# A change to a kernel

A Trainium2 kernel in Tile. Each change is traced through the code before it is run; then its result is given, and at the end why.

## The inputs

From the reference program:

~~~python
D_MODEL = 1024
BATCH = 1
SEQ = 256
DEPTH = 2
DEC_BATCH = 1
DEC_SEQ = 64
PAST_LEN = 256
CHUNK = 64
HEAD_DIM = 64
A_HEADS = D_MODEL // (2 * HEAD_DIM)
B_HEADS = D_MODEL // (2 * HEAD_DIM)
A_WIDTH = A_HEADS * HEAD_DIM
B_WIDTH = B_HEADS * HEAD_DIM
MIX_WIDTH = A_WIDTH + B_WIDTH
A_PAST_CHUNKS = 8
A_PAST = A_PAST_CHUNKS * CHUNK
A_BAND = A_PAST + CHUNK
REL_CLIP = 128
N_REL = 2 * REL_CLIP + 1
IDX_HEADS = 8
IDX_DIM = 64
TOPK_MAX = 256
Q_BLOCK = CHUNK
ROPE_THETA = 10000.0
D_FF = 4 * D_MODEL
LN_EPS = 1e-5
DN_ALPHA = (2 * DEPTH) ** 0.25
DN_BETA = (8 * DEPTH) ** -0.25
IN_SIZES = (A_WIDTH, A_WIDTH, A_WIDTH, B_WIDTH, B_WIDTH, B_WIDTH, IDX_HEADS * IDX_DIM, IDX_DIM, IDX_HEADS)
IN_WIDTH = 3 * A_WIDTH + 3 * B_WIDTH + IDX_HEADS * IDX_DIM + IDX_DIM + IDX_HEADS
kernel_name = 'hybrid_chunkband_dsa_streaming_encoder_step'
_drawn_inputs = setup_inputs
def setup_inputs(seed: int = 0) -> dict:
    key = jax.random.key(seed)
    ks = jax.random.split(key, 20)
    f32 = jnp.float32
    a_keep = min(A_PAST, PAST_LEN)
    x_prompt = jax.random.normal(ks[0], (BATCH, SEQ, D_MODEL), f32)
    x_sample = jax.random.normal(ks[1], (DEC_BATCH, DEC_SEQ, D_MODEL), f32)
    cache_a_k = jax.random.normal(ks[2], (DEPTH, DEC_BATCH, a_keep, A_HEADS, HEAD_DIM), f32)
    cache_a_v = jax.random.normal(ks[3], (DEPTH, DEC_BATCH, a_keep, A_HEADS, HEAD_DIM), f32) * DN_BETA
    cache_b_k = jax.random.normal(ks[4], (DEPTH, DEC_BATCH, PAST_LEN, B_HEADS, HEAD_DIM), f32)
    cache_b_v = jax.random.normal(ks[5], (DEPTH, DEC_BATCH, PAST_LEN, B_HEADS, HEAD_DIM), f32) * DN_BETA
    cache_b_kidx = jax.random.normal(ks[6], (DEPTH, DEC_BATCH, PAST_LEN, IDX_DIM), f32)
    v_a0 = 2 * A_WIDTH
    v_b0 = 3 * A_WIDTH + 2 * B_WIDTH
    col_scale = jnp.ones((IN_WIDTH,), f32).at[v_a0:v_a0 + A_WIDTH].set(DN_BETA).at[v_b0:v_b0 + B_WIDTH].set(DN_BETA)
    w_in = jax.random.normal(ks[7], (DEPTH, D_MODEL, IN_WIDTH), f32) * D_MODEL ** -0.5 * col_scale
    rel_bias = jax.random.normal(ks[8], (DEPTH, A_HEADS, N_REL), f32) * 0.5
    w_out = jax.random.normal(ks[9], (DEPTH, MIX_WIDTH, D_MODEL), f32) * MIX_WIDTH ** -0.5 * DN_BETA
    ln1_g = 1.0 + 0.05 * jax.random.normal(ks[10], (DEPTH, D_MODEL), f32)
    ln1_b = 0.02 * jax.random.normal(ks[11], (DEPTH, D_MODEL), f32)
    w_up = jax.random.normal(ks[12], (DEPTH, D_MODEL, D_FF), f32) * D_MODEL ** -0.5 * DN_BETA
    w_down = jax.random.normal(ks[13], (DEPTH, D_FF, D_MODEL), f32) * D_FF ** -0.5 * DN_BETA
    ln2_g = 1.0 + 0.05 * jax.random.normal(ks[14], (DEPTH, D_MODEL), f32)
    ln2_b = 0.02 * jax.random.normal(ks[15], (DEPTH, D_MODEL), f32)
    return {'x_prompt': x_prompt, 'x_sample': x_sample,
            'cache_a_k': cache_a_k, 'cache_a_v': cache_a_v,
            'cache_b_k': cache_b_k, 'cache_b_v': cache_b_v, 'cache_b_kidx': cache_b_kidx,
            'w_in': w_in, 'rel_bias': rel_bias, 'w_out': w_out,
            'ln1_g': ln1_g, 'ln1_b': ln1_b, 'w_up': w_up, 'w_down': w_down,
            'ln2_g': ln2_g, 'ln2_b': ln2_b}
def setup_inputs(seed=0):
    import zlib
    import numpy as np
    out = dict(_drawn_inputs(seed))
    spreads = {}
    factors = {'cache_a_k': 4.623, 'cache_a_v': 3.633, 'rel_bias': 4.458}
    for name, (base, spread) in spreads.items():
        noise = np.random.default_rng([zlib.crc32(name.encode()), seed]).standard_normal(out[name].shape)
        drawn = base * np.exp(spread * noise) if base else spread * noise
        out[name] = __import__('jax').numpy.asarray(drawn.astype(out[name].dtype))
    for name, factor in factors.items():
        out[name] = (out[name] * factor).astype(out[name].dtype)
    return out
~~~

## The kernel

This version passes the check below.

~~~python
from contextlib import ExitStack
from functools import partial
import numpy as np
import concourse.bass as bass
import concourse.tile as tile
from concourse import mybir
from concourse._compat import with_exitstack
from concourse.masks import make_identity
F32 = mybir.dt.float32
F32R = mybir.dt.float32r
AF = mybir.ActivationFunctionType
ALU = mybir.AluOpType
P = 128
DEPTH = 2
D = 1024
KD = D // P
TP = 256
TS = 64
T = TP + TS
TX = T + 2
HD = 64
NPAIR = 4
NKEY = 320
PAST = 256
DFF = 4096
NF = DFF // P
ALPHA = (2 * DEPTH) ** 0.25
EPS = 1e-5
WI_SCALE = float(np.float32((8 * 64) ** -0.5))
NEG = -1.0e30
TAKEN = -3.0e38
BARRED = -1.0e38
N_UNIT = 67
N_DIST = 447
AHEAD = 4
N_DEFER = 8
N_OUTER = 2
W_IN_ORDER = (
    [("qi", j) for j in range(4)]
    + [("va", j) for j in range(3)]
    + [(n, j) for j in range(3) for n in ("qa", "ka")]
    + [(n, j) for j in range(3) for n in ("kb", "qb", "vb")]
    + [("kb", 3), ("qb", 3), ("qa", 3), ("ka", 3), ("vb", 3), ("va", 3)]
)
W_IN_AT = {"qa": 0, "ka": 512, "va": 1024, "qb": 1536, "kb": 2048, "vb": 2560, "qi": 3072}
KI_AT = 3584
N_IN = 1 + len(W_IN_ORDER)
LAYER_UNITS = N_IN + 8 + 32 + 32
OUT_K_ORDER = [0, 1, 2, 4, 5, 6, 7, 3]
NEXT = 3 * 0.136
@with_exitstack
def encoder_step(ctx: ExitStack, tc: tile.TileContext, a: dict):
    nc = tc.nc
    ctx.enter_context(tc.manual_schedule())
    const = ctx.enter_context(tc.tile_pool(name="const", bufs=1))
    sb = ctx.enter_context(tc.tile_pool(name="sb", bufs=1))
    ps = ctx.enter_context(tc.tile_pool(name="ps", bufs=1, space=bass.MemoryType.PSUM))
    def ct(shape, name, dt=F32):
        return const.tile(shape, dt, name=name, tag=name)
    uid = [0]
    def st(shape, tag, bufs, dt=F32):
        uid[0] += 1
        return sb.tile(shape, dt, name=f"{tag}_{uid[0]}", tag=tag, bufs=bufs)
    def acc(tag, bufs):
        uid[0] += 1
        return ps.tile([P, 512], F32, name=f"{tag}_{uid[0]}", tag=tag, bufs=bufs)
    def main_acc():
        return acc("mm", 5)
    def side_acc():
        return acc("at", 3)
    def unit(dt=F32, w=T):
        return st([P, 3 * P], "u", N_UNIT, dt)[:, :w]
    def temp(tag, bufs):
        return st([P, T], tag, bufs)
    clock = [0.0]
    agenda = []
    def later(dt, fn, *args):
        agenda.append((clock[0] + dt, len(agenda), fn, args))
    def advance(dt):
        clock[0] += dt
        while agenda:
            i = min(range(len(agenda)), key=lambda i: agenda[i][0])
            if agenda[i][0] > clock[0]:
                break
            _, _, fn, args = agenda.pop(i)
            fn(*args)
    def flush():
        while agenda:
            advance(NEXT)
    units = []
    for l in range(DEPTH):
        units.append((l, None))
        units += [(l, c) for c in range(LAYER_UNITS - 1)]
    raw = {}
    split = {}
    at = {"raw": 0, "split": 0}
    def load_raw(i):
        l, c = units[i]
        if c is None:
            t = st([P, 2, KD, P], "raw", 2)
            nc.sync.dma_start(t[:, 0, :, :72], a["w_ki"][l])
            raw[i] = t[:, 0, :, :72]
        elif c % 2 == 0:
            t = st([P, 2, KD, P], "raw", 2)
            if i == 1:
                nc.sync.dma_start(t[:, 0], a["w_all"][l, 0, :, 0])
                nc.sync.dma_start(t[:, 1], a["w_all"][l, 0, :, 1])
            else:
                nc.sync.dma_start(t, a["w_all"][l, c // 2])
            raw[i] = t[:, 0]
            raw[i + 1] = t[:, 1]
    def need_raw(upto):
        while at["raw"] <= min(upto, len(units) - 1):
            load_raw(at["raw"])
            at["raw"] += 1
    def prefetch(upto):
        while at["split"] <= min(upto, len(units) - 1):
            i = at["split"]
            need_raw(i)
            w = raw.pop(i)
            n = w.shape[2]
            hi = st([P, KD, P], "wh", 5, F32R)[:, :, :n]
            lo = st([P, KD, P], "wl", 5, F32R)[:, :, :n]
            nc.scalar.activation(hi, w, AF.Copy)
            nc.vector.tensor_tensor(lo, w, hi.bitcast(F32), op=ALU.subtract)
            split[i] = (hi, lo)
            at["split"] += 1
            if units[i][1] is None or units[i][1] % 2:
                need_raw(i + 3)
    def mm3(out, i, k, xh, xl, first, last):
        hi, lo = split[i]
        nc.tensor.matmul(out, hi[:, k], xh, start=first, stop=False)
        nc.tensor.matmul(out, hi[:, k], xl, start=False, stop=False)
        nc.tensor.matmul(out, lo[:, k], xh, start=False, stop=last)
        advance(NEXT)
    x = ct([P, KD, T], "x")
    rh = ct([P, KD, TX], "rh", F32R)
    rl = ct([P, KD, TX], "rl", F32R)
    ident = ct([P, P], "ident")
    mean_w = ct([P, P], "mean_w")
    eps = ct([P, 1], "eps")
    rope = ct([P, 4, T], "rope")
    ln = ct([P, DEPTH, 4, KD], "ln")
    xs = [(unit(F32R), unit(F32R)) for _ in range(KD)]
    for g in range(4):
        nc.sync.dma_start(x[:, 2 * g:2 * g + 2], a["xT"][:, 2 * g:2 * g + 2])
        if g == 0:
            need_raw(0)
    need_raw(2)
    for k in range(KD):
        if k == 1:
            prefetch(0)
        nc.scalar.activation(xs[k][0], x[:, k], AF.Copy)
        nc.vector.tensor_tensor(xs[k][1], x[:, k], xs[k][0].bitcast(F32), op=ALU.subtract)
    make_identity(nc, ident)
    nc.gpsimd.memset(mean_w, 1.0 / D)
    nc.gpsimd.memset(eps, EPS)
    nc.sync.dma_start(rope, a["rope"])
    nc.sync.dma_start(ln, a["ln"])
    stats = []
    def project(i, defer, use):
        prefetch(i + AHEAD)
        n = split[i][0].shape[2]
        p = main_acc()
        for k in range(KD):
            if defer:
                mm3(p[:n, :TX], i, k, rh[:, k], rl[:, k], k == 0, k == KD - 1)
            else:
                mm3(p[:n, :T], i, k, xs[k][0], xs[k][1], k == 0, k == KD - 1)
        def settle():
            if not stats:
                later(NEXT, settle)
                return
            mu, rstd = stats
            c, u = st([P, 2], "c", 6), temp("z", 3)[:n]
            nc.vector.tensor_copy(c[:n], p[:n, T:TX])
            nc.vector.scalar_tensor_tensor(u, mu[:n], c[:n, 0:1], p[:n, :T], op0=ALU.mult, op1=ALU.add)
            nc.vector.tensor_tensor(u, u, rstd[:n], op=ALU.mult)
            later(NEXT, use, (u, c[:n, 1:2]))
        if defer:
            settle()
        else:
            use((p[:n, :T], None))
    def evacuate(dst, src, scale=1.0):
        s, b = src
        if b is None:
            nc.scalar.activation(dst, s, AF.Copy, scale=scale)
        else:
            nc.scalar.activation(dst, s, AF.Identity, bias=b, scale=scale)
    def swap(dst, src):
        for q in range(4):
            nc.scalar.activation(dst[32 * q:32 * q + 32], src[32 * (q ^ 1):32 * (q ^ 1) + 32], AF.Copy)
    def rotate(t, f, sw, c):
        nc.vector.tensor_tensor(t, f, rope[:, c], op=ALU.mult)
        nc.vector.tensor_tensor(sw, sw, rope[:, c + 1], op=ALU.mult)
        nc.vector.tensor_tensor(t, t, sw, op=ALU.add)
    def roped(t, src, c, out, then):
        f, sw = unit(), unit()
        evacuate(f, src)
        swap(sw, f)
        def turn():
            rotate(t, f, sw, c)
            if out is not None:
                nc.sync.dma_start(out, t)
            then()
        later(2.4, turn)
    def value(v, src, out, then):
        f = unit()
        evacuate(f, src)
        nc.sync.dma_start(out, f)
        def turn():
            pt = side_acc()
            for c, n in ((0, P), (1, P), (2, TS)):
                nc.tensor.transpose(pt[:n, c * P:(c + 1) * P], f[:, c * P:c * P + n], ident)
            nc.scalar.activation(v[:, 0:2], pt[:, 0:2 * P].rearrange("p (c d) -> p c d", c=2), AF.Copy)
            nc.scalar.activation(v[:TS, 2], pt[:TS, 2 * P:3 * P], AF.Copy)
            then()
        later(1.6, turn)
    def bias_tiles(l, j):
        e = a["rel"]
        bp, bs = [unit(w=3 * P) for _ in range(2)], unit()
        for h in range(2):
            off = e.offset + (l * 8 + 2 * j + h) * N_DIST
            for dst, at0, n, m in ((bp[h][:, 0:P], 192, P, P), (bp[h][:, P:], 64, P, 2 * P),
                                   (bs[64 * h:64 * h + 64], 0, TS, NKEY)):
                nc.sync.dma_start(dst, bass.AP(tensor=e.tensor, offset=off + at0, ap=[[1, n], [1, m]]))
            nc.gpsimd.memset(bp[h][64:P, 64:P], NEG)
            nc.gpsimd.memset(bp[h][64:P, 5 * 64:6 * 64], NEG)
        return bp, bs
    class Pair:
        def __init__(self, l, br, j, add):
            self.q, self.k, self.v = unit(), unit(), unit(w=3 * P).rearrange("p (c d) -> p c d", c=3)
            self.o = unit(F32R), unit(F32R)
            self.flip = br == "a"
            self.add = add
            self.kc, self.vc = unit(w=PAST), unit(w=PAST).rearrange("p (c d) -> p c d", c=2)
            nc.sync.dma_start(self.kc, a["kc" + br][l, j])
            nc.sync.dma_start(self.vc, a["vc" + br][l, j])
            self.cols = (slice(192, T), slice(64, 192), slice(0, 64)) if self.flip else (
                slice(0, P), slice(P, 2 * P), slice(TP, T))
            self.have = set()
            self.done = False
        def got(self, what):
            self.have.add(what)
            if what in "qk" and {"q", "k"} <= self.have:
                later(NEXT, self.scores)
            if {"v", "p"} <= self.have:
                later(1.4, self.output)
        def scores(self):
            if not self.add:
                later(NEXT, self.scores)
                return
            q, k = self.q, self.k
            t0, t1, ts = self.cols
            banks = [side_acc() for _ in range(3)]
            for h in range(2):
                r = slice(64 * h, 64 * h + 64)
                nc.tensor.matmul(banks[h][:, 0:P], q[r, t0], k[r, 0:P], start=True, stop=True)
                nc.tensor.matmul(banks[h][:, P:3 * P], q[r, t1], k[r, 0:2 * P], start=True, stop=True)
            for h in range(2):
                r = slice(64 * h, 64 * h + 64)
                nc.tensor.matmul(banks[2][r, 0:PAST], q[r, ts], self.kc[r], start=True, stop=True)
                nc.tensor.matmul(banks[2][r, PAST:NKEY], q[r, ts], k[r, TP:T], start=True, stop=True)
            later(NEXT, self.peaks, banks)
        def peaks(self, banks):
            add_p, add_s = self.add
            self.sp = [unit(w=3 * P) for _ in range(2)]
            self.ss = unit()
            self.mx, self.sums = st([P, 5], "mx", 3), st([P, 5], "sums", 3)
            self.parts = []
            for h in range(2):
                for c0, c1 in ((0, P), (P, 3 * P)):
                    self.parts.append((self.sp[h][:, c0:c1], banks[h][:, c0:c1], add_p[h][:, c0:c1]))
            self.parts.append((self.ss, banks[2][:, :NKEY], add_s))
            for i, (dst, s, add) in enumerate(self.parts):
                nc.vector.tensor_tensor_reduce(dst, s, add, scale=1.0, scalar=-3.0e38, op0=ALU.add, op1=ALU.max,
                                               accum_out=self.mx[:, i:i + 1])
            nc.vector.tensor_scalar(self.mx, self.mx, -1.0, None, op0=ALU.mult)
            later(1.2, self.exps)
        def exps(self):
            for i, (p, _, _) in enumerate(self.parts):
                nc.scalar.activation(p, p, AF.Exp, bias=self.mx[:, i:i + 1], scale=1.0,
                                     accum_out=self.sums[:, i:i + 1])
            later(2.4, self.normalise)
        def normalise(self):
            nc.vector.reciprocal(self.sums, self.sums)
            for i, (p, _, _) in enumerate(self.parts):
                nc.vector.tensor_scalar(p, p, self.sums[:, i:i + 1], None, op0=ALU.mult)
            later(1.2, self.turn)
        def turn(self):
            self.pt = []
            for h, p in enumerate((*self.sp, self.ss)):
                t = side_acc()
                pt = unit(w=3 * P)
                for c, n in ((0, P), (1, P), (2, P if h < 2 else TS)):
                    nc.tensor.transpose(t[:n, c * P:(c + 1) * P], p[:, c * P:c * P + n], ident)
                if h == 0:
                    nc.scalar.activation(pt, t[:, :3 * P], AF.Copy)
                elif h == 1:
                    nc.vector.tensor_copy(pt, t[:, :3 * P])
                else:
                    nc.scalar.activation(pt[:, :2 * P], t[:, :2 * P], AF.Copy)
                    nc.scalar.activation(pt[:TS, 2 * P:], t[:TS, 2 * P:3 * P], AF.Copy)
                self.pt.append(pt)
            self.got("p")
        def output(self):
            t0, t1, ts = self.cols
            v, vc, pt, p = self.v, self.vc, self.pt, side_acc()
            for h in range(2):
                r = slice(64 * h, 64 * h + 64)
                nc.tensor.matmul(p[r, t0], v[:, 0, r], pt[h][:, 0:P], start=True, stop=True)
                nc.tensor.matmul(p[r, t1], v[:, 0, r], pt[h][:, P:2 * P], start=True, stop=False)
                nc.tensor.matmul(p[r, t1], v[:, 1, r], pt[h][:, 2 * P:3 * P], start=False, stop=True)
                for c in range(2):
                    nc.tensor.matmul(p[r, ts], vc[:, c, r], pt[2][:, c * P + 64 * h:c * P + 64 * h + 64],
                                     start=c == 0, stop=False)
                nc.tensor.matmul(p[r, ts], v[:TS, 2, r], pt[2][:TS, 2 * P + 64 * h:2 * P + 64 * h + 64],
                                 start=False, stop=True)
            later(NEXT, self.finish, p)
        def finish(self, p):
            pv = p[:, T - 1::-1] if self.flip else p[:, :T]
            nc.scalar.activation(self.o[0], pv, AF.Copy)
            nc.vector.tensor_tensor(self.o[1], pv, self.o[0].bitcast(F32), op=ALU.subtract)
            self.done = True
    class Index:
        def __init__(self, l):
            self.l = l
            self.q = [unit() for _ in range(4)]
            self.kx = unit(w=PAST)
            nc.sync.dma_start(self.kx, a["kidx"][l])
            self.mask = []
        def keys(self, src):
            self.kw, self.kd, self.sw, self.k = unit(), unit(), unit(), unit()
            evacuate(self.kw[:72], src)
            for h in range(2):
                nc.scalar.activation(self.kd[64 * h:64 * h + 64], self.kw[0:64], AF.Copy)
            swap(self.sw, self.kd)
            later(2.8, self.turn)
        def turn(self):
            kw = self.kw
            rotate(self.k, self.kd, self.sw, 0)
            nc.sync.dma_start(a["o_ki"][self.l], self.k[0:64])
            pw = side_acc()
            i8 = ident[64:72, 64:72]
            for c in range(2):
                nc.tensor.matmul(pw[:, 8 * c:8 * c + 8], kw[64:72, c * P:(c + 1) * P], i8, start=True, stop=True)
            for c in range(2):
                nc.tensor.matmul(pw[64 * c:64 * c + 64, 16:24], kw[64:72, TP:T], i8, start=True, stop=True)
            self.w = st([P, 24], "wi", 1)
            nc.vector.tensor_scalar(self.w, pw[:, 0:24], WI_SCALE, None, op0=ALU.mult)
            self.sp, self.ss = unit(w=3 * P), unit()
            self.cuts = ((self.sp, 0, P), (self.sp, P, 3 * P), (self.ss, 0, NKEY))
        def got(self, j):
            later(0.8, self.dots, 2 * j)
            later(2.4, self.dots, 2 * j + 1)
        def dots(self, h):
            q, k, r = self.q[h // 2], self.k, slice(64 * (h % 2), 64 * (h % 2) + 64)
            p1, p2 = side_acc(), side_acc()
            nc.tensor.matmul(p1[:, 0:P], q[r, 0:P], k[r, 0:P], start=True, stop=True)
            nc.tensor.matmul(p1[:, P:3 * P], q[r, P:2 * P], k[r, 0:2 * P], start=True, stop=True)
            for c in range(2):
                nc.tensor.matmul(p2[64 * c:64 * c + 64, 0:PAST], q[r, TP:T], self.kx[r], start=True, stop=True)
                nc.tensor.matmul(p2[64 * c:64 * c + 64, PAST:NKEY], q[r, TP:T], k[r, TP:T], start=True, stop=True)
            later(NEXT, self.clip, h, p1, p2)
        def clip(self, h, p1, p2):
            rp, rs = unit(w=3 * P), unit()
            nc.scalar.activation(rp, p1[:, 0:3 * P], AF.Relu)
            nc.scalar.activation(rs, p2[:, 0:NKEY], AF.Relu)
            later(0.8, self.weigh, h, rp, rs)
        def weigh(self, h, rp, rs):
            for i, (sc, c0, c1) in enumerate(self.cuts):
                w = self.w[:, 8 * i + h:8 * i + h + 1]
                r = (rp, rp, rs)[i][:, c0:c1]
                if h == 0:
                    nc.vector.tensor_scalar(sc[:, c0:c1], r, w, None, op0=ALU.mult)
                else:
                    nc.vector.scalar_tensor_tensor(sc[:, c0:c1], r, w, sc[:, c0:c1], op0=ALU.mult, op1=ALU.add)
            if h == 7:
                nc.vector.memset(self.sp[0:64, 64:P], BARRED)
                nc.vector.memset(self.sp[0:64, 5 * 64:6 * 64], BARRED)
                later(NEXT, self.pick, 0)
        def pick(self, n):
            now = [c for c, rounds in zip(self.cuts, (8, 8, 10)) if n < rounds]
            tops = [st([P, 8], "m8", 4) for _ in now]
            for m8, (sc, c0, c1) in zip(tops, now):
                nc.vector.max(m8, sc[:, c0:c1])
            for m8, (sc, c0, c1) in zip(tops, now):
                nc.vector.match_replace(out=sc[:, c0:c1], in_to_replace=m8, in_values=sc[:, c0:c1], imm_value=TAKEN)
            if n < 9:
                later(2.4, self.pick, n + 1)
                return
            for sc in (self.sp, self.ss):
                nc.vector.tensor_scalar(sc, sc, -2.0e38, NEG, op0=ALU.is_gt, op1=ALU.mult)
            self.mask += [(self.sp, self.sp), self.ss]
    class Norm:
        def __init__(self, l, which, ahead):
            self.g, self.b = ln[:, l, 2 * which], ln[:, l, 2 * which + 1]
            self.ahead = ahead
            self.s1, self.s2 = temp("s1", 1), temp("s2", 1)
            self.left = KD
            if ahead:
                gb = ln[:, l, 2 * which:2 * which + 2].rearrange("p a k -> p k a")
                nc.scalar.activation(rh[:, :, T:TX], gb, AF.Copy)
                nc.vector.tensor_tensor(rl[:, :, T:TX], gb, rh[:, :, T:TX].bitcast(F32), op=ALU.subtract)
        def add(self, m, psum):
            r = x[:, m]
            nc.vector.scalar_tensor_tensor(r, r, ALPHA, psum, op0=ALU.mult, op1=ALU.add)
            if self.ahead:
                nc.scalar.activation(rh[:, m, :T], r, AF.Copy, scale=self.g[:, m:m + 1])
            sq = self.s2 if self.left == KD else temp("sq", 2)
            nc.scalar.activation(sq, r, AF.Square)
            later(NEXT, self.sum, m, sq)
        def sum(self, m, sq):
            r = x[:, m]
            if self.ahead:
                nc.vector.scalar_tensor_tensor(rl[:, m, :T], r, self.g[:, m:m + 1], rh[:, m, :T].bitcast(F32),
                                               op0=ALU.mult, op1=ALU.subtract)
            if self.left == KD:
                nc.vector.tensor_copy(self.s1, r)
            else:
                nc.vector.tensor_tensor(self.s1, self.s1, r, op=ALU.add)
                nc.vector.tensor_tensor(self.s2, self.s2, sq, op=ALU.add)
            self.left -= 1
            if not self.left:
                later(2.0 if self.ahead else 0, self.measure)
        def measure(self):
            pm, pe = side_acc(), side_acc()
            nc.tensor.matmul(pm[:, :T], mean_w, self.s1, start=True, stop=True)
            nc.tensor.matmul(pe[:, :T], mean_w, self.s2, start=True, stop=True)
            self.mu, self.rstd = temp("mu", 1), temp("rstd", 1)
            nc.scalar.activation(self.rstd, pm[:, :T], AF.Square)
            nc.scalar.activation(self.mu, pm[:, :T], AF.Copy, scale=-1.0)
            nc.vector.tensor_tensor(self.rstd, pe[:, :T], self.rstd, op=ALU.subtract)
            nc.scalar.activation(self.rstd, self.rstd, AF.Sqrt, bias=eps, scale=1.0)
            nc.vector.reciprocal(self.rstd, self.rstd)
            stats[:] = [self.mu, self.rstd]
        def apply(self, k, to=None):
            r = x[:, k]
            nc.vector.tensor_tensor(r, r, self.mu, op=ALU.add)
            nc.vector.tensor_tensor(r, r, self.rstd, op=ALU.mult)
            if to is not None:
                nc.scalar.activation(to[0], r, AF.Identity, bias=self.b[:, k:k + 1], scale=self.g[:, k:k + 1])
                later(0.8, self.rest, k, to)
            else:
                self.rest(k, None)
        def rest(self, k, to):
            r = x[:, k]
            nc.vector.tensor_scalar(r, r, self.g[:, k:k + 1], self.b[:, k:k + 1], op0=ALU.mult, op1=ALU.add)
            if to is not None:
                nc.vector.tensor_tensor(to[1], r, to[0].bitcast(F32), op=ALU.subtract)
    norm = None
    for l in range(DEPTH):
        base = l * LAYER_UNITS
        index = Index(l)
        pairs = {}
        def take(name, j, src):
            if name == "ki":
                index.keys(src)
            elif name == "qi":
                roped(index.q[j], src, 0, None, lambda: index.got(j))
            else:
                p, kind, br = pairs[name[1], j], name[0], name[1]
                if kind == "v":
                    value(p.v, src, a["o_" + name][l, j], lambda: p.got("v"))
                elif br == "b":
                    roped(getattr(p, kind), src, 2 if kind == "q" else 0, a["o_kb"][l, j] if kind == "k" else None,
                          lambda: p.got(kind))
                elif kind == "q":
                    evacuate(p.q, (src[0][:, T - 1::-1], src[1]), scale=HD ** -0.5)
                    later(1.2, p.got, kind)
                else:
                    evacuate(p.k, src)
                    nc.sync.dma_start(a["o_ka"][l, j], p.k)
                    later(1.2, p.got, kind)
        for s in range(N_IN):
            name, j = ("ki", 0) if s == 0 else W_IN_ORDER[s - 1]
            br = name[1]
            if name[1] in "ab" and (br, j) not in pairs:
                pairs[br, j] = Pair(l, br, j, bias_tiles(l, j) if br == "a" else index.mask)
            project(base + s, l > 0 and s < N_DEFER, partial(take, name, j))
        wo = base + N_IN
        stats.clear()
        norm = Norm(l, 0, True)
        prefetch(wo + AHEAD)
        accs = [main_acc() for _ in range(N_OUTER)]
        order = [pairs["ab"[k // 4], k % 4] for k in OUT_K_ORDER]
        for i, k in enumerate(OUT_K_ORDER):
            while not order[i].done:
                advance(NEXT)
            for m in range(N_OUTER):
                mm3(accs[m][:, :T], wo + m, k, *order[i].o, i == 0, i == KD - 1)
        for m in range(KD):
            if m < N_OUTER:
                p = accs[m]
            else:
                prefetch(wo + m + AHEAD)
                p = main_acc()
                for i, k in enumerate(OUT_K_ORDER):
                    mm3(p[:, :T], wo + m, k, *order[i].o, i == 0, i == KD - 1)
            norm.add(m, p[:, :T])
        hid = {}
        def hidden(f, src):
            u, b = src
            hid[f] = hh, hl = unit(F32R), unit(F32R)
            nc.scalar.activation(u, u, AF.Relu, bias=b)
            nc.scalar.activation(hh, u, AF.Square)
            later(1.4, hidden_rest, u, hh, hl)
        def hidden_rest(u, hh, hl):
            h = temp("h", 2)
            nc.vector.tensor_tensor(h, u, u, op=ALU.mult)
            nc.vector.tensor_tensor(hl, h, hh.bitcast(F32), op=ALU.subtract)
        for f in range(NF):
            project(wo + KD + f, True, partial(hidden, f))
        wd = wo + KD + NF
        final = l == DEPTH - 1
        before = norm
        for m in range(KD):
            later(2.0, before.apply, m)
            if m == 0:
                later(6.0, lambda: None)
            p = main_acc()
            for c in range(4):
                prefetch(wd + 4 * m + c + AHEAD)
                for k in range(KD):
                    mm3(p[:, :T], wd + 4 * m + c, k, *hid[KD * c + k], c + k == 0, c == 3 and k == KD - 1)
            if m == 0:
                norm = Norm(l, 1, not final)
                stats.clear()
            norm.add(m, p[:, :T])
        if not final:
            xs = [(unit(F32R), unit(F32R)) for _ in range(KD)]
            def renew(k, norm=norm, to=xs):
                if stats:
                    norm.apply(k, to[k])
                else:
                    later(NEXT, renew, k)
            for k in range(KD):
                later(5.0 + 2.2 * k, renew, k)
    flush()
    for k in range(KD):
        norm.apply(k)
        nc.sync.dma_start(a["o_y"][:, k], x[:, k])
def rope_tables():
    half = HD // 2
    inv = np.float32(10000.0) ** (-np.arange(half, dtype=np.float32) / np.float32(half))
    ang = np.arange(T, dtype=np.float32)[None, :] * inv.astype(np.float32)[:, None]
    c, s = np.cos(ang).astype(np.float32), np.sin(ang).astype(np.float32)
    cos = np.concatenate([c, c, c, c], 0)
    sin = np.concatenate([-s, s, -s, s], 0)
    scale = np.float32(HD ** -0.5)
    return np.ascontiguousarray(np.stack([cos, sin, cos * scale, sin * scale], 1))
def lay_out(i):
    c = np.ascontiguousarray
    xt = np.concatenate([i["x_prompt"][0], i["x_sample"][0]], 0)
    out = {"xT": c(xt.T.reshape(KD, P, T).transpose(1, 0, 2)), "rope": rope_tables()}
    w = i["w_in"].reshape(DEPTH, KD, P, -1)
    out["w_ki"] = c(w[:, :, :, KI_AT:KI_AT + 72].transpose(0, 2, 1, 3))
    def blocks(w, starts):
        b = np.stack([w[:, :, :, s:s + P] for s in starts], 1)
        return b.transpose(0, 1, 3, 2, 4)
    parts = [blocks(w, [W_IN_AT[n] + P * j for n, j in W_IN_ORDER])]
    parts.append(blocks(i["w_out"].reshape(DEPTH, KD, P, D), range(0, D, P)))
    parts.append(blocks(i["w_up"].reshape(DEPTH, KD, P, DFF), range(0, DFF, P)))
    wd = i["w_down"].reshape(DEPTH, 4, KD, P, KD, P).transpose(0, 4, 1, 3, 2, 5)
    parts.append(wd.reshape(DEPTH, 32, P, KD, P))
    wa = np.concatenate(parts, 1)
    out["w_all"] = c(wa.reshape(DEPTH, 50, 2, P, KD, P).transpose(0, 1, 3, 2, 4, 5))
    for br in "ab":
        k = i[f"cache_{br}_k"][:, 0]
        out["kc" + br] = c(k.reshape(DEPTH, PAST, NPAIR, P).transpose(0, 2, 3, 1))
        v = i[f"cache_{br}_v"][:, 0]
        out["vc" + br] = c(v.reshape(DEPTH, 2, P, NPAIR, P).transpose(0, 3, 2, 1, 4))
    ki = i["cache_b_kidx"][:, 0].transpose(0, 2, 1)
    out["kidx"] = c(np.concatenate([ki, ki], 1))
    r = i["rel_bias"]
    out["rel"] = c(np.concatenate([np.repeat(r[:, :, 256:], N_DIST - 256, 2), r[:, :, :0:-1]], 2))
    lns = np.stack([i["ln1_g"], i["ln1_b"], i["ln2_g"], i["ln2_b"]], 1)
    out["ln"] = c(lns.reshape(DEPTH, 4, KD, P).transpose(3, 0, 1, 2))
    return out
_OUTS = {
    "o_y": (P, KD, T),
    "o_ka": (DEPTH, NPAIR, P, T), "o_va": (DEPTH, NPAIR, P, T),
    "o_kb": (DEPTH, NPAIR, P, T), "o_vb": (DEPTH, NPAIR, P, T),
    "o_ki": (DEPTH, HD, T),
}
def kernel(**inputs):
    import concourse.bacc as bacc
    from concourse.bass_utils import run_bass_kernel_spmd
    arrays = lay_out({k: np.asarray(v) for k, v in inputs.items()})
    nc = bacc.Bacc("TRN2", target_bir_lowering=False, num_devices=1)
    aps = {}
    for name, v in arrays.items():
        aps[name] = nc.dram_tensor(name, v.shape, mybir.dt.from_np(v.dtype), kind="ExternalInput").ap()
    for name, shape in _OUTS.items():
        aps[name] = nc.dram_tensor(name, shape, F32, kind="ExternalOutput").ap()
    with tile.TileContext(nc) as tc:
        encoder_step(tc, aps)
    r = run_bass_kernel_spmd(nc, [arrays], core_ids=[0]).results[0]
    c = np.ascontiguousarray
    y = np.asarray(r["o_y"]).transpose(1, 0, 2).reshape(D, T).T
    out = [c(y[None, :TP]), c(y[None, TP:])]
    heads = {}
    for n in ("ka", "va", "kb", "vb"):
        heads[n] = np.asarray(r["o_" + n]).reshape(DEPTH, 8, HD, T).transpose(0, 3, 1, 2)[:, None]
    heads["ki"] = np.asarray(r["o_ki"]).transpose(0, 2, 1)[:, None]
    order = ("ka", "va", "kb", "vb", "ki")
    return tuple(out + [c(heads[n][:, :, :TP]) for n in order] + [c(heads[n][:, :, TP:]) for n in order])
~~~

## The check

Each version is built for the chip and then run in the instruction-level simulator with its race detector on. The run must end, and the outputs must be finite and agree with the reference within bounds. A version can fail by a data race, a semaphore race, a deadlock, NaN or inf, wrong values, a read of memory that it has not written, or a refusal by the build. The simulator fills memory that was never written with NaN and refuses most reads of bytes that still belong to an earlier tile. Tile gives a tile its slot at its first write; tiles of one tag take their slots in the order in which the code first writes them, while other ready work may be reordered; a deadlock over slots is found when the kernel is built.

## Change 1, to the kernel above

~~~diff
--- before.py
+++ after.py
@@ -35,12 +35,15 @@
 AHEAD = 4
 N_DEFER = 8
 N_OUTER = 2
+WAIT = {"lo": 1.4, "rope": 4.0, "scores": 2.0, "peaks": 0.8, "exps": 2.4, "normalise": 4.0, "turn": 2.4, "output": 2.4,
+        "finish": 0.4, "value": 2.0, "keys": 4.4, "dots": 1.6, "dots2": 3.2, "clip": 0.4, "weigh": 1.6, "pick": 2.4,
+        "a": 1.6, "measure": 6.0, "hidden": 1.6}
 W_IN_ORDER = (
     [("qi", j) for j in range(4)]
     + [("va", j) for j in range(3)]
     + [(n, j) for j in range(3) for n in ("qa", "ka")]
-    + [(n, j) for j in range(3) for n in ("kb", "qb", "vb")]
-    + [("kb", 3), ("qb", 3), ("qa", 3), ("ka", 3), ("vb", 3), ("va", 3)]
+    + [(n, j) for j in range(2) for n in ("kb", "qb", "vb")]
+    + [("kb", 2), ("qb", 2), ("kb", 3), ("qb", 3), ("qa", 3), ("ka", 3), ("vb", 2), ("vb", 3), ("va", 3)]
 )
 W_IN_AT = {"qa": 0, "ka": 512, "va": 1024, "qb": 1536, "kb": 2048, "vb": 2560, "qi": 3072}
 KI_AT = 3584
@@ -116,17 +119,20 @@
     def prefetch(upto):
         while at["split"] <= min(upto, len(units) - 1):
             i = at["split"]
-            need_raw(i)
+            while i not in raw:
+                advance(NEXT)
             w = raw.pop(i)
             n = w.shape[2]
             hi = st([P, KD, P], "wh", 5, F32R)[:, :, :n]
             lo = st([P, KD, P], "wl", 5, F32R)[:, :, :n]
             nc.scalar.activation(hi, w, AF.Copy)
-            nc.vector.tensor_tensor(lo, w, hi.bitcast(F32), op=ALU.subtract)
             split[i] = (hi, lo)
             at["split"] += 1
-            if units[i][1] is None or units[i][1] % 2:
-                need_raw(i + 3)
+            later(WAIT["lo"], split_rest, i, hi, lo, w)
+    def split_rest(i, hi, lo, w):
+        nc.vector.tensor_tensor(lo, w, hi.bitcast(F32), op=ALU.subtract)
+        if units[i][1] is None or units[i][1] % 2:
+            need_raw(i + 3)
     def mm3(out, i, k, xh, xl, first, last):
         hi, lo = split[i]
         nc.tensor.matmul(out, hi[:, k], xh, start=first, stop=False)
@@ -150,6 +156,7 @@
     for k in range(KD):
         if k == 1:
             prefetch(0)
+            flush()
         nc.scalar.activation(xs[k][0], x[:, k], AF.Copy)
         nc.vector.tensor_tensor(xs[k][1], x[:, k], xs[k][0].bitcast(F32), op=ALU.subtract)
     make_identity(nc, ident)
@@ -203,7 +210,7 @@
             if out is not None:
                 nc.sync.dma_start(out, t)
             then()
-        later(2.4, turn)
+        later(WAIT["rope"], turn)
     def value(v, src, out, then):
         f = unit()
         evacuate(f, src)
@@ -215,7 +222,7 @@
             nc.scalar.activation(v[:, 0:2], pt[:, 0:2 * P].rearrange("p (c d) -> p c d", c=2), AF.Copy)
             nc.scalar.activation(v[:TS, 2], pt[:TS, 2 * P:3 * P], AF.Copy)
             then()
-        later(1.6, turn)
+        later(WAIT["value"], turn)
     def bias_tiles(l, j):
         e = a["rel"]
         bp, bs = [unit(w=3 * P) for _ in range(2)], unit()
@@ -243,9 +250,9 @@
         def got(self, what):
             self.have.add(what)
             if what in "qk" and {"q", "k"} <= self.have:
-                later(NEXT, self.scores)
+                later(WAIT["scores"], self.scores)
             if {"v", "p"} <= self.have:
-                later(1.4, self.output)
+                later(WAIT["output"], self.output)
         def scores(self):
             if not self.add:
                 later(NEXT, self.scores)
@@ -261,7 +268,7 @@
                 r = slice(64 * h, 64 * h + 64)
                 nc.tensor.matmul(banks[2][r, 0:PAST], q[r, ts], self.kc[r], start=True, stop=True)
                 nc.tensor.matmul(banks[2][r, PAST:NKEY], q[r, ts], k[r, TP:T], start=True, stop=True)
-            later(NEXT, self.peaks, banks)
+            later(WAIT["peaks"], self.peaks, banks)
         def peaks(self, banks):
             add_p, add_s = self.add
             self.sp = [unit(w=3 * P) for _ in range(2)]
@@ -276,17 +283,17 @@
                 nc.vector.tensor_tensor_reduce(dst, s, add, scale=1.0, scalar=-3.0e38, op0=ALU.add, op1=ALU.max,
                                                accum_out=self.mx[:, i:i + 1])
             nc.vector.tensor_scalar(self.mx, self.mx, -1.0, None, op0=ALU.mult)
-            later(1.2, self.exps)
+            later(WAIT["exps"], self.exps)
         def exps(self):
             for i, (p, _, _) in enumerate(self.parts):
                 nc.scalar.activation(p, p, AF.Exp, bias=self.mx[:, i:i + 1], scale=1.0,
                                      accum_out=self.sums[:, i:i + 1])
-            later(2.4, self.normalise)
+            later(WAIT["normalise"], self.normalise)
         def normalise(self):
             nc.vector.reciprocal(self.sums, self.sums)
             for i, (p, _, _) in enumerate(self.parts):
                 nc.vector.tensor_scalar(p, p, self.sums[:, i:i + 1], None, op0=ALU.mult)
-            later(1.2, self.turn)
+            later(WAIT["turn"], self.turn)
         def turn(self):
             self.pt = []
             for h, p in enumerate((*self.sp, self.ss)):
@@ -316,7 +323,7 @@
                                      start=c == 0, stop=False)
                 nc.tensor.matmul(p[r, ts], v[:TS, 2, r], pt[2][:TS, 2 * P + 64 * h:2 * P + 64 * h + 64],
                                  start=False, stop=True)
-            later(NEXT, self.finish, p)
+            later(WAIT["finish"], self.finish, p)
         def finish(self, p):
             pv = p[:, T - 1::-1] if self.flip else p[:, :T]
             nc.scalar.activation(self.o[0], pv, AF.Copy)
@@ -335,7 +342,7 @@
             for h in range(2):
                 nc.scalar.activation(self.kd[64 * h:64 * h + 64], self.kw[0:64], AF.Copy)
             swap(self.sw, self.kd)
-            later(2.8, self.turn)
+            later(WAIT["keys"], self.turn)
         def turn(self):
             kw = self.kw
             rotate(self.k, self.kd, self.sw, 0)
@@ -351,8 +358,8 @@
             self.sp, self.ss = unit(w=3 * P), unit()
             self.cuts = ((self.sp, 0, P), (self.sp, P, 3 * P), (self.ss, 0, NKEY))
         def got(self, j):
-            later(0.8, self.dots, 2 * j)
-            later(2.4, self.dots, 2 * j + 1)
+            later(WAIT["dots"], self.dots, 2 * j)
+            later(WAIT["dots2"], self.dots, 2 * j + 1)
         def dots(self, h):
             q, k, r = self.q[h // 2], self.k, slice(64 * (h % 2), 64 * (h % 2) + 64)
             p1, p2 = side_acc(), side_acc()
@@ -361,12 +368,12 @@
             for c in range(2):
                 nc.tensor.matmul(p2[64 * c:64 * c + 64, 0:PAST], q[r, TP:T], self.kx[r], start=True, stop=True)
                 nc.tensor.matmul(p2[64 * c:64 * c + 64, PAST:NKEY], q[r, TP:T], k[r, TP:T], start=True, stop=True)
-            later(NEXT, self.clip, h, p1, p2)
+            later(WAIT["clip"], self.clip, h, p1, p2)
         def clip(self, h, p1, p2):
             rp, rs = unit(w=3 * P), unit()
             nc.scalar.activation(rp, p1[:, 0:3 * P], AF.Relu)
             nc.scalar.activation(rs, p2[:, 0:NKEY], AF.Relu)
-            later(0.8, self.weigh, h, rp, rs)
+            later(WAIT["weigh"], self.weigh, h, rp, rs)
         def weigh(self, h, rp, rs):
             for i, (sc, c0, c1) in enumerate(self.cuts):
                 w = self.w[:, 8 * i + h:8 * i + h + 1]
@@ -387,7 +394,7 @@
             for m8, (sc, c0, c1) in zip(tops, now):
                 nc.vector.match_replace(out=sc[:, c0:c1], in_to_replace=m8, in_values=sc[:, c0:c1], imm_value=TAKEN)
             if n < 9:
-                later(2.4, self.pick, n + 1)
+                later(WAIT["pick"], self.pick, n + 1)
                 return
             for sc in (self.sp, self.ss):
                 nc.vector.tensor_scalar(sc, sc, -2.0e38, NEG, op0=ALU.is_gt, op1=ALU.mult)
@@ -422,7 +429,7 @@
                 nc.vector.tensor_tensor(self.s2, self.s2, sq, op=ALU.add)
             self.left -= 1
             if not self.left:
-                later(2.0 if self.ahead else 0, self.measure)
+                later(WAIT["measure"] if self.ahead else 0, self.measure)
         def measure(self):
             pm, pe = side_acc(), side_acc()
             nc.tensor.matmul(pm[:, :T], mean_w, self.s1, start=True, stop=True)
@@ -467,11 +474,11 @@
                           lambda: p.got(kind))
                 elif kind == "q":
                     evacuate(p.q, (src[0][:, T - 1::-1], src[1]), scale=HD ** -0.5)
-                    later(1.2, p.got, kind)
+                    later(WAIT["a"] - WAIT["scores"] if kind == "k" else 0, p.got, kind)
                 else:
                     evacuate(p.k, src)
                     nc.sync.dma_start(a["o_ka"][l, j], p.k)
-                    later(1.2, p.got, kind)
+                    later(WAIT["a"] - WAIT["scores"] if kind == "k" else 0, p.got, kind)
         for s in range(N_IN):
             name, j = ("ki", 0) if s == 0 else W_IN_ORDER[s - 1]
             br = name[1]
@@ -504,7 +511,7 @@
             hid[f] = hh, hl = unit(F32R), unit(F32R)
             nc.scalar.activation(u, u, AF.Relu, bias=b)
             nc.scalar.activation(hh, u, AF.Square)
-            later(1.4, hidden_rest, u, hh, hl)
+            later(WAIT["hidden"], hidden_rest, u, hh, hl)
         def hidden_rest(u, hh, hl):
             h = temp("h", 2)
             nc.vector.tensor_tensor(h, u, u, op=ALU.mult)
@@ -535,7 +542,7 @@
                 else:
                     later(NEXT, renew, k)
             for k in range(KD):
-                later(5.0 + 2.2 * k, renew, k)
+                later(WAIT["measure"] + 4.0 + 1.8 * k, renew, k)
     flush()
     for k in range(KD):
         norm.apply(k)
~~~

### Trace

1. The diff, hunk by hunk.
- `WAIT` holds new agenda delays. `W_IN_ORDER` moves `("vb", 2)` behind `("ka", 3)`, which also reorders `w_all` in `lay_out`.
- `prefetch` now waits with `while i not in raw: advance(NEXT)`. The `lo` subtract and `need_raw(i + 3)` move to `split_rest`, 1.4 later. Tags `raw` (2), `wh` (5), `wl` (5).
- A `flush()` follows `prefetch(0)`.
- `roped`, `value`, `Pair` and `Index` get longer delays. Tags `at` (3 PSUM banks), `u` (67), `mx`, `sums`, `wi`.
- `measure` moves from 2.0 to 6.0. Tags `mm` (5), `mu`, `rstd`.
- `p.got` for the a branch gets delay 0 (q) or -0.4 (k). `hidden_rest` moves to 1.6, `renew` to 10.0 + 1.8k.

2. Weight order. The list holds 4 + 3 + 6 + 6 + 9 = 28 entries, as before. `N_IN` = 29, `LAYER_UNITS` = 101, and 28 + 8 + 32 + 32 = 100 blocks match `reshape(DEPTH, 50, 2, ...)`. Host and kernel read the same list.

3. Does the `raw` loop end? `need_raw(2)` fills raw[0..2]. The `flush()` runs `split_rest(0)`, which calls `need_raw(3)` and fills raw[3], raw[4]. So `project(0)` splits units 1 to 4 at t = 0 (t counted from the first `mm3`) with no advance. `split_rest(2)` loads units 5 and 6, and `split_rest(4)` loads 7 and 8, both at about 1.6. Each project then prefetches one unit whose load was traced earlier.

4. Is `lo` written before `mm3` reads it? Unit 0 is covered by the `flush()`. One project lasts 8 × 0.408 = 3.264. Unit i+4 is split at the start of project i, and its `lo` is traced 1.4 later, more than three projects before use. With `wl` at 5 slots, `lo` of unit i+4 takes the slot of unit i-1, whose matmuls are already traced. A `raw` tile is reloaded only inside `split_rest` of its last unit, after the subtracts of all its units.

5. Agenda timing. Events fire only in `advance`, on multiples of 0.408 (ticks), and `later` adds to the current clock. Delays round up to ticks: 4.0 → 10, 1.6 → 4, 3.2 → 8, 0.4 → 1, 4.4 → 11, 2.0 → 5, 0.8 → 2. Project s ends at tick 8(s+1), and its `use` runs after the last `advance` of that tick.

6. Index chain, layer 0.
- `keys` runs at tick 8 and `Index.turn` at 19, which writes `self.k` and `self.w`.
- qi j is projected at s = 1+j, ending at 16 + 8j. Its rope turn is at 26 + 8j, so `dots` even at 30 + 8j and odd at 34 + 8j: ticks 30, 34, ..., 58. All come after 19.
- `clip` follows at +1 and `weigh` at +5, in h order. `weigh(7)` is at 63 and `pick(0)` at 64. Nine steps of 6 ticks put the mask at tick 118.

7. `at` banks against `value`. va0 is s = 5 and ends at 48, with its turn at 53. va1 turns at 61 and va2 at 69. The `dots` hold two banks over ticks 50-51, 54-55 and 58-59. Each value turn writes and reads one bank within one call, outside those windows. No more than three banks are needed.

8. a-branch scores. `scores` takes all three `at` tiles with `banks = [side_acc() for _ in range(3)]`. They are read only in `peaks`, now 2 ticks later instead of 1. Any `side_acc()` first written on the tick between needs a fourth bank. Does one land there?
- ka0 is s = 9 and ends at 80. `got` has a negative delay and fires at 81. Scores run at 86, peaks 88, exps 94 (2.4 → 6), normalise 104, turn 110, output 116, finish 117.
- ka1 (s = 11) gives scores 102, peaks 104, turn 126, output 132.
- ka2 (s = 13) gives scores 118, peaks 120, turn 142, output 148.
- The windows are 86-88, 102-104 and 118-120. Finish of a0 at 117 precedes the scores at 118, so these windows are clear.

9. b-branch, pair 0.
- kb0 is s = 14 and ends at 120, qb0 s = 15 ends at 128, vb0 s = 16 ends at 136.
- qb0's rope turn is at 138 and `got("q")` gives scores at 143, with the mask ready since 118. Peaks run at 145.
- vb0 turns at 141 and a2 turns at 142, both finished within their calls. Tick 144 holds no `at` user.
- The chain continues with exps 151, normalise 161, turn 167 and output 173.

10. b-branch, pair 1.
- kb1 is s = 17, qb1 s = 18 ending at 152, vb1 s = 19 ending at 160.
- qb1 turns at 162, scores run at 167 and peaks at 169. vb1 turns at 165.
- At tick 167 both b0's `turn` and b1's `scores` fire. b0's turn is due at 161 × 0.408 + 2.4 = 68.088, and b1's scores at 162 × 0.408 + 2.0 = 68.096. `advance` takes the smallest time, so the turn goes first and reads each bank in its own call. This is close but ordered.
- b1 continues with exps 175, normalise 185, turn 191 and output 197.

11. The new tail.
- kb2 s = 20, qb2 s = 21 ends at 176, turns at 186, scores 191, peaks 193. b1's turn is due at 185t + 2.4 and the scores at 186t + 2.0, so the turn is again first.
- kb3 s = 22, qb3 s = 23 ends at 192, turns at 202, scores 207, peaks 209.
- qa3 s = 24, ka3 s = 25 ends at 208, `got` at 209, scores 214, peaks 216.
- b2: exps 199, normalise 209, turn 215.

12. Tick 215 lies between a3's `scores` (214) and its `peaks` (216). Exact due times, with t = 0.408: a3's scores are due at 209t + 2.0 = 213.9t and fire at 214. b2's turn is due at 209t + 2.4 = 214.9t and fires at 215. a3's peaks are due at 214t + 0.8 = 215.96t and fire at 216. The offsets hold: b2 peaks 193, +6 = 199, +10 (9.8) = 209. Project ends stay on 8(s+1), since step 3 shows no extra advance inside `prefetch`.

13. Following the slot at tick 215. b2's `turn` allocates `t = side_acc()` three times while a3's three banks fill the tag.
- For h = 0 the transposes on TensorE wait for a bank, which is released only by a3's `tensor_tensor_reduce` reads on VectorE.
- For h = 1, `nc.vector.tensor_copy(pt, t[:, :3 * P])` is traced at 215, before those reads at 216.
- The Trainium skill, page "PSUM — Partial Sum Buffer", states that the VectorE queue is strict FIFO.
- Under `tc.manual_schedule()` and the code order, the copy waits on transposes, the transposes wait on a bank, and the bank waits on VectorE reads queued behind the copy. That is a cycle.
- The code of `manual_schedule` is not printed. Even if other ready work is reordered, the peaks cannot go ahead: their `u` tiles `self.sp` are first written after b2's `pt` tiles, and tiles of one tag are first written in code order. So a3's `self.sp` (tag `u`, tick 216) must follow b2's `pt` (tag `u`, tick 215), which needs an `at` bank that only those peaks free. The cycle stands even with reordering.

14. Remaining places, briefly. `measure` at 6.0 (15 ticks after the last `sum`) leaves up-projections at ticks 8 and 16 waiting in `settle`, which is two or three `mm` banks of 5. `renew` for k = 7 is due at 22.6, before project 8 at 26.1 reads `xs`. Neither is reached before step 13.

15. Forecast. Steps 2 to 11 close. In layer 0, b2's `turn` needs a fourth `at` bank while a3's scores hold all three, and the first-write order of tag `u` puts the releasing `peaks` behind the blocked `pt` writes. This follows from the traced order on every schedule, so the build is expected to report a slot deadlock before any run.

Verdict before the run: it deadlocks (chance of passing: 7 in 100).

### Result

The version deadlocked.

~~~text
DeadlockException: Deadlock detected!
Tile at_391_1889 (needed by I-1891, InstMatmult from kernel.py::303) is waiting for a slot of tag 'at' of pool 'ps' (bufs=3); all of that tag's slots are held by at_388_1875, at_389_1876, at_390_1877.
If the tiles on a line above must be live at the same time, raise bufs= for their tag or give some of them another tag.
  line 603, in kernel: with tile.TileContext(nc) as tc:
~~~

## Trying a fix

Steps 12 and 13 already found this: at_388, at_389 and at_390 are the banks of a3's `scores`, and at_391 is the `side_acc()` tile that b2's `turn` transposes into at tick 215, before a3's `peaks` is traced.

~~~diff
--- before.py
+++ after.py
@@ -70,5 +70,16 @@
     def main_acc():
         return acc("mm", 5)
-    def side_acc():
+    held = {}
+    def release(key):
+        if key in held:
+            _, fn, args = held.pop(key)
+            fn(*args)
+    def hold(n, dt, fn, *args):
+        key = object()
+        held[key] = (n, fn, args)
+        later(dt, release, key)
+    def side_acc(n=1):
+        while sum(e[0] for e in held.values()) + n > 3:
+            release(next(iter(held)))
         return acc("at", 3)
     def unit(dt=F32, w=T):
@@ -260,5 +271,5 @@
             q, k = self.q, self.k
             t0, t1, ts = self.cols
-            banks = [side_acc() for _ in range(3)]
+            banks = [side_acc(3) for _ in range(3)]
             for h in range(2):
                 r = slice(64 * h, 64 * h + 64)
@@ -269,5 +280,5 @@
                 nc.tensor.matmul(banks[2][r, 0:PAST], q[r, ts], self.kc[r], start=True, stop=True)
                 nc.tensor.matmul(banks[2][r, PAST:NKEY], q[r, ts], k[r, TP:T], start=True, stop=True)
-            later(WAIT["peaks"], self.peaks, banks)
+            hold(3, WAIT["peaks"], self.peaks, banks)
         def peaks(self, banks):
             add_p, add_s = self.add
@@ -324,5 +335,5 @@
                 nc.tensor.matmul(p[r, ts], v[:TS, 2, r], pt[2][:TS, 2 * P + 64 * h:2 * P + 64 * h + 64],
                                  start=False, stop=True)
-            later(WAIT["finish"], self.finish, p)
+            hold(1, WAIT["finish"], self.finish, p)
         def finish(self, p):
             pv = p[:, T - 1::-1] if self.flip else p[:, :T]
@@ -363,5 +374,5 @@
         def dots(self, h):
             q, k, r = self.q[h // 2], self.k, slice(64 * (h % 2), 64 * (h % 2) + 64)
-            p1, p2 = side_acc(), side_acc()
+            p1, p2 = side_acc(2), side_acc(2)
             nc.tensor.matmul(p1[:, 0:P], q[r, 0:P], k[r, 0:P], start=True, stop=True)
             nc.tensor.matmul(p1[:, P:3 * P], q[r, P:2 * P], k[r, 0:2 * P], start=True, stop=True)
@@ -369,5 +380,5 @@
                 nc.tensor.matmul(p2[64 * c:64 * c + 64, 0:PAST], q[r, TP:T], self.kx[r], start=True, stop=True)
                 nc.tensor.matmul(p2[64 * c:64 * c + 64, PAST:NKEY], q[r, TP:T], k[r, TP:T], start=True, stop=True)
-            later(WAIT["clip"], self.clip, h, p1, p2)
+            hold(2, WAIT["clip"], self.clip, h, p1, p2)
         def clip(self, h, p1, p2):
             rp, rs = unit(w=3 * P), unit()
@@ -432,5 +443,5 @@
                 later(WAIT["measure"] if self.ahead else 0, self.measure)
         def measure(self):
-            pm, pe = side_acc(), side_acc()
+            pm, pe = side_acc(2), side_acc(2)
             nc.tensor.matmul(pm[:, :T], mean_w, self.s1, start=True, stop=True)
             nc.tensor.matmul(pe[:, :T], mean_w, self.s2, start=True, stop=True)
~~~

When the three banks cannot serve a caller, the oldest pending `peaks`, `clip` or `finish` is traced first, so the reads that free `at` precede the next write. The same guard covers both layers. None of the three takes an `at` bank, so there is no recursion. Their results come at most two ticks early. The remaining risk is tag `u`, roughly 55 of 67 in attention and 64 in the down projection, or another wait that the first fault hid. Chance of passing: 84 in 100.

The patched version passed the check.

The run confirms that the build and the simulator accept the patched version; it was not run on a chip. It does not show which holders were released early, nor test any `side_acc(n)` or `hold` line alone, and the `u` counts in the forecast stay estimates. The patch cures the fault for the check. It cuts short the wait before `peaks`, `clip` or `finish` only where a later `side_acc` lacks a bank; of these three waits the change had lengthened only the one before `peaks`.

## Why change 1 failed

The check's rule decides the case: tiles of one tag are first written in code order. The `self.sp` tiles that `peaks` writes use tag `u`, so they come after the blocked `pt` tiles of `turn`, while the banks wait for `peaks`.

Before the change `peaks` came `NEXT` after `scores`, on the following tick, so no whole tick lay between them.

On the patched code, a bank's reads are traced before its next write.

On a chip. The build stops while the instructions are being ordered, so no program exists and nothing reaches a chip.

The trace in hindsight. The mechanism in steps 8 and 13 decided it, and the ticks of step 12 hold: the message names three consecutive holders, and line 303 of the changed file is the transpose in `Pair.turn`. The FIFO argument of step 13 rested on the unprinted `manual_schedule`, as the step itself said; the `u` order argument stands without it. Step 1 is false on "get longer delays" for `finish` and `clip`, which go from 0.408 to 0.4, and for `pick`, which stays at 2.4. Step 14 miscounts one point: `measure` fires at tick 16, before the second up-projection calls `settle`, so only the first one waits for `stats`. The patched version passed, so no second fault that the guard leaves uncured was hidden behind this one for the check.

To carry over. When one stage holds slots of a tag until a later agenda event reads them, list every other allocation of that tag that can fire in between, including one that fires on the reader's own tick with an earlier due time, and check that the free slots suffice for it.
